# A change to a kernel

A Trainium2 kernel in Tile. Each change is traced through the code before it is run; then its result is given, and at the end why.

## The inputs

From the reference program:

~~~python
D_MODEL = 1024
BATCH = 1
SEQ = 256
DEPTH = 2
D_FF = 2816
NORM_EPS = 1e-6
NSA_HEADS = 8
NSA_KV_HEADS = 2
NSA_GROUP = NSA_HEADS // NSA_KV_HEADS
NSA_HEAD_DIM = 64
CMP_BLOCK = 32
CMP_STRIDE = 16
SEL_BLOCK = 64
SEL_TOPK = 16
WINDOW = 512
Q_BLOCK = 128
ROPE_THETA = 10000.0
FORCE_SCORE = 1e4
SSD_HEADS = 16
SSD_HEAD_DIM = 64
SSD_D_INNER = SSD_HEADS * SSD_HEAD_DIM
SSD_GROUPS = 2
SSD_STATE = 128
SSD_CONV = 4
SSD_CHUNK = 128
SSD_NORM_EPS = 1e-5
RWKV_HEAD_DIM = 64
RWKV_HEADS = D_MODEL // RWKV_HEAD_DIM
DECAY_LORA = 64
AAA_LORA = 64
GATE_LORA = 160
RWKV_GN_EPS = 64e-5
N_EVEN = (DEPTH + 1) // 2
N_ODD = DEPTH // 2
NSA_Q_W = NSA_HEADS * NSA_HEAD_DIM
NSA_KV_W = NSA_KV_HEADS * NSA_HEAD_DIM
SSD_XBC = SSD_D_INNER + 2 * SSD_GROUPS * SSD_STATE
IN_SPLITS = (NSA_Q_W, NSA_KV_W, NSA_KV_W, NSA_KV_W, NSA_KV_W, NSA_KV_W, NSA_KV_W,
             NSA_HEADS * 3, SSD_D_INNER, SSD_XBC, SSD_HEADS)
IN_WIDTH = sum(IN_SPLITS)
MIX_OUT_WIDTH = NSA_Q_W + SSD_D_INNER
def setup_inputs(seed=0):
    out = dict(first_inputs(seed))
    for name, value in second_inputs(seed + 1).items():
        if name != "x":
            out[name + "_2"] = value
    return out
def setup_inputs(seed=0):
    import zlib
    import numpy as np
    out = dict(_drawn_inputs(seed))
    spreads = {}
    factors = {'a_cmp_pe_k': 8.0,
     'a_cmp_pe_v': 8.0,
     'c_w1': 8.0,
     'c_w2': 8.0,
     'c_ln_b': 3.984,
     'norm_g_2': 6.185,
     'lam_q2_2': 8.0,
     'subln_g_2': 8.0,
     'final_g_2': 2.672}
    for name, (base, spread) in spreads.items():
        noise = np.random.default_rng([zlib.crc32(name.encode()), seed]).standard_normal(out[name].shape)
        drawn = base * np.exp(spread * noise) if base else spread * noise
        out[name] = __import__('jax').numpy.asarray(drawn.astype(out[name].dtype))
    for name, factor in factors.items():
        out[name] = (out[name] * factor).astype(out[name].dtype)
    return out
~~~

## The kernel

This version passes the check below. Parts that the changes do not touch are left out, as marked.

~~~python
import itertools
import math
from contextlib import ExitStack
import numpy as np
import concourse.bass as bass
import concourse.tile as tile
from concourse import mybir
F32 = mybir.dt.float32
FR = mybir.dt.float32r
BF = mybir.dt.bfloat16
I32 = mybir.dt.int32
AF = mybir.ActivationFunctionType
OP = mybir.AluOpType
AX = mybir.AxisListType.X
PSUM = bass.MemoryType.PSUM
T = 256
D = 1024
TM = T + 16
F = 2816
KT = D // 128
FT = F // 128
EPS = 1e-6
def _tables():
# ... lines 24 to 55 left out
    c["hcos"] = np.tile(np.cos(ang2), (4, 1))
# ... lines 57 to 61 left out
CTAB = _tables()
PACKS = {
# ... lines 64 to 68 left out
def consts():
    return {f"c_{p}": np.ascontiguousarray(np.concatenate([CTAB[k] for k in ks], 1)) for p, ks in PACKS.items()}
SHARED = {"qr0", "qr1", "kr0", "kr1", "ropeA", "ropeB", "P", "PT", "R", "E", "yt", "xds", "xd", "state", "ecs", "sq", "zs", "vbd", "yh", "yl"}
UW, NRAW, NHL = 1024, 3, 4
# ... lines 73 to 76 left out
class Net:
    def __init__(self, ctx, tc, a):
# ... lines 79 to 81 left out
        self.const = ctx.enter_context(tc.tile_pool(name="const", bufs=1))
        self.io = ctx.enter_context(tc.tile_pool(name="io", bufs=1))
        self.wp = ctx.enter_context(tc.tile_pool(name="wp", bufs=1))
        self.sm = ctx.enter_context(tc.tile_pool(name="sm", bufs=4))
        self.ps = ctx.enter_context(tc.tile_pool(name="ps", bufs=1, space=PSUM))
        self.n = 0
        self.x = [self.io.tile([128, D], F32, name=f"x{t}") for t in range(2)]
# ... lines 89 to 92 left out
    def load_pack(self, p, pool):
        w = sum(CTAB[k].shape[1] for k in PACKS[p])
        t = pool.tile([128, w], F32, name=self.nm("cp"), tag=f"cp{p}")
        self.nc.sync.dma_start(t, self.a[f"c_{p}"])
        o = 0
        for k in PACKS[p]:
            self.ctab[k] = t[:, o:o + CTAB[k].shape[1]]
            o += CTAB[k].shape[1]
    def c(self, name):
        return self.ctab[name]
    def phase(self, pool, nraw=0, nhl=0, tmp=None):
        self.pool, self.nloc, self.unit = pool, (nraw, nhl), 0
        self.tmp, self.local = tmp, None
        self.background, self.rate = [], 0
    def t512(self, name):
        tag, bufs = self.tmp
        return self.pool.tile([128, 512], F32, name=self.nm(name), tag=tag, bufs=bufs)
    def slot(self, tag, dt, common, local):
        if not local or self.unit % (common + local) < common:
            return self.wp.tile([128, UW], dt, name=self.nm(tag), tag=tag, bufs=common)
        if self.local:
            pool, tag, bufs = self.local
            return pool.tile([128, UW], dt, name=self.nm(tag), tag=tag, bufs=bufs)
        return self.pool.tile([128, UW], dt, name=self.nm(tag), tag="x" + tag, bufs=local)
    def tick(self, n):
        while n and self.background:
            try:
                next(self.background[0])
                n -= 1
            except StopIteration:
                self.background.pop(0)
    def drain(self):
        self.tick(1 << 20)
    def nm(self, s):
        self.n += 1
        return f"{s}_{self.n}"
    def psum_p(self):
        return self.psum("pj", 2)
    def psum(self, tag="at", bufs=4):
        return self.ps.tile([128, 512], F32, name=self.nm(tag), tag=tag, bufs=bufs)
    def tr_psum(self):
        return self.psum("tr", 2)
    def small(self, n, tag, dt=F32, bufs=4):
        return self.sm.tile([128, n], dt, name=self.nm(tag), tag=tag, bufs=bufs)
    def weight(self, src, kt, cols, srcs=None, gain=None):
        nc = self.nc
        raw = self.slot("raw", F32, NRAW, self.nloc[0])
        r = raw[:, : kt * cols].rearrange("p (k c) -> p k c", k=kt)
        for dst, s in srcs(r) if srcs else [(r, src)]:
            nc.sync.dma_start(dst, s)
        out = self.split(r, kt, cols, gain)
        self.tick(self.rate)
        return out
# ... lines 146 to 159 left out
    def mm3(self, out, xh, xl, wh, wl, start, stop, w_stationary=False):
        mm = self.nc.tensor.matmul
        if w_stationary:
            mm(out, wh, xh, start=start, stop=False)
            mm(out, wh, xl, start=False, stop=False)
            mm(out, wl, xh, start=False, stop=stop)
        else:
            mm(out, xh, wh, start=start, stop=False)
            mm(out, xh, wl, start=False, stop=False)
            mm(out, xl, wh, start=False, stop=stop)
    def rsqrt_steps(self, y, i, w, p, v, scalar=False):
        V_ = self.nc.vector
        def yyv():
            if scalar:
                V_.scalar_tensor_tensor(w, y, v, y, op0=OP.mult, op1=OP.mult)
            else:
                V_.tensor_tensor(w, y, y, OP.mult)
                V_.tensor_tensor(w, w, v, OP.mult)
        V_.tensor_single_scalar(i, v.bitcast(I32), 1, op=OP.logical_shift_right)
# ... lines 179 to 185 left out
        V_.scalar_tensor_tensor(y, p, 1.875, y, op0=OP.add, op1=OP.mult)
        return y
    def rsqrt(self, v, n, tag="rs"):
        i = self.small(n, tag + "i", I32, 2)
        y, w, p = (self.small(n, tag + c, F32, 2) for c in "ywp")
        return self.rsqrt_steps(y, i, w, p, v, n == 1)
    def rstd_of(self, src, n, eps, tag):
        nc = self.nc
        v = self.small(1, tag + "v", F32, 2)
        if n == 2:
            nc.vector.scalar_tensor_tensor(v, src[:, 0:1], eps, src[:, 1:2], op0=OP.add, op1=OP.add)
        else:
            nc.vector.tensor_scalar(v, src, eps, None, op0=OP.add)
        return self.rsqrt(v, 1, tag)
    def load_const(self):
        nc, a = self.nc, self.a
        for t in range(2):
            nc.sync.dma_start(self.x[t], a["x"][0, t * 128:(t + 1) * 128, :])
        gn = self.const.tile([120, 128], F32, name="gn")
        nc.sync.dma_start(gn[0:96], a["norm_gains"].rearrange("l i (k p) -> (l i k) p", p=128))
        nc.sync.dma_start(gn[96:112], a["norm_g_2"].rearrange("l (k p) -> (l k) p", p=128))
        nc.sync.dma_start(gn[112:120], a["subln_g_2"].rearrange("l (k p) -> (l k) p", p=128))
        p = self.tr_psum()
        nc.tensor.transpose(p[:, :120], gn, self.ident[:120, :120])
        self.gT = self.const.tile([128, 120], F32, name="gT")
        nc.vector.tensor_copy(self.gT, p[:, :120])
    def gain(self, layer, i, k):
        c = (layer * 6 + i) * 8 + k
        return self.gT[:, c:c + 1]
    def rstd_x(self, t):
        nc = self.nc
        ss = self.small(2, f"fss{t}", F32, 2)
        for j in range(2):
            junk = self.io.tile([128, 512], BF, name=self.nm("junk"), tag="junk", bufs=1)
            nc.scalar.activation(junk, self.x[t][:, j * 512:(j + 1) * 512], AF.Square, scale=D ** -0.5, accum_out=ss[:, j:j + 1])
        return self.rstd_of(ss, 2, EPS, f"frs{t}")
# ... lines 222 to 238 left out
    def xT(self, t, layer, i, norm=False):
        nc = self.nc
        if t == 0:
            self.xh = self.io.tile([128, KT, 272], FR, name=self.nm("xh"), tag="xh", bufs=1)
            self.xl = self.io.tile([128, KT, 272], FR, name=self.nm("xl"), tag="xl", bufs=1)
        c = slice(t * 128, (t + 1) * 128)
        def evac(k, p):
            g = self.gain(layer, i, k)
            nc.scalar.activation(self.xh[:, k, c], p, AF.Copy, scale=g)
            nc.vector.scalar_tensor_tensor(self.xl[:, k, c], p, g, self.xh[:, k, c], op0=OP.mult, op1=OP.subtract)
        self.transposed(t, self.rstd_x(t) if norm else None, evac)
    def residual(self, t, banks, layer, i, c):
        nc = self.nc
        ss = self.small(2, "rss", F32, 2)
        hg = [self.t512("hg") for _ in range(2)]
        for j in range(2):
            junk = self.io.tile([128, 512], BF, name=self.nm("junk"), tag="junk", bufs=1)
            nc.scalar.activation(junk, banks[j], AF.Square, scale=D ** -0.5, accum_out=ss[:, j:j + 1])
            nc.vector.scalar_tensor_tensor(hg[j], banks[j], c, self.gb[j], op0=OP.mult, op1=OP.mult)
        r = self.rstd_of(ss, 2, EPS, "res")
        for j in range(2):
            s = slice(j * 512, (j + 1) * 512)
            nc.vector.scalar_tensor_tensor(self.x[t][:, s], hg[j], r, self.x[t][:, s], op0=OP.mult, op1=OP.add)
    def load_gain(self, layer, i):
        self.gb = [self.t512("gb") for _ in range(2)]
        for j in range(2):
            self.nc.sync.dma_start(self.gb[j], self.a["norm_gains"][layer, i, j * 512:(j + 1) * 512].partition_broadcast(128))
    def ffn_pre(self, layer, which):
        gi = 0 if which == 1 else 4
        def pre(t):
            self.xT(t, layer, gi)
            if t == 0:
                self.rstd = [None, None]
            self.rstd[t] = self.rstd_x(t)
        return pre
    def ffn(self, layer, which, nxt):
# ... lines 275 to 279 left out
        with tc.tile_pool(name=self.nm("ffn"), bufs=1) as fp:
# ... lines 281 to 283 left out
            for c in range(6):
                w = 512 if c < 5 else 256
                nt = w // 128
                hth.append(fp.tile([128, nt, T], FR, name=self.nm("hth"), tag=f"hth{c}"))
                htl.append(fp.tile([128, nt, T], FR, name=self.nm("htl"), tag=f"htl{c}"))
# ... lines 289 to 293 left out
                def load(i, u):
                    units[i, u] = self.weight((wg, wu)[i][:, u * kq:(u + 1) * kq, cs], kq, w)
                def run(i, t, k):
                    h, l = units[i, k // kq]
                    tk = slice(t * 128, (t + 1) * 128)
                    self.mm3((gp, up)[i][t][:, :w], self.xh[:, k, tk], self.xl[:, k, tk], h[:, k % kq, :], l[:, k % kq, :], k == 0, k == KT - 1)
# ... lines 300 to 313 left out
                for t in range(2):
                    s = fp.tile([128, 512], F32, name=self.nm("s"), tag="s", bufs=2)
# ... lines 316 to 326 left out
    def chmajor(self, xi, w, nct, evac, n=T):
        for b in range(nct // 2):
            units = [self.weight(w[:, u * 4:(u + 1) * 4, b * 256:(b + 1) * 256], 4, 256) for u in range(2)]
            bank = self.psum_p()
            for q in range(2):
                for k in range(KT):
                    h, l = xi(k)
                    wh, wl = units[k // 4]
                    cs = slice(q * 128, (q + 1) * 128)
                    self.mm3(bank[:, q * 256:(q + 1) * 256], h, l, wh[:, k % 4, cs], wl[:, k % 4, cs], k == 0, k == KT - 1, True)
            evac(b * 2, bank.rearrange("p (q c) -> p q c", q=2))
# ... lines 338 to 354 left out
        def run(k, t, j):
            h, l = units[k]
            tk = slice(t * 128, (t + 1) * 128)
            js = slice(j * 512, (j + 1) * 512)
            xh, xl = xi(k)
            self.mm3(banks[t][j], xh[:, tk], xl[:, tk], h[:, 0, js], l[:, 0, js], k == 0, k == nk - 1)
# ... lines 361 to 394 left out
    def rope_tok(self, pool, out, src, t, off, dims):
# ... lines 396 to 399 left out
        def b(x, extra):
            for _ in range(extra):
                x = x[:, None]
            return x
        tot = int(np.prod(dims))
        A = pool.tile([128, 512], F32, name=self.nm("ropeA"), tag="t2k", bufs=N2K)
        B = pool.tile([128, 512], F32, name=self.nm("ropeB"), tag="t2k", bufs=N2K)
# ... lines 407 to 421 left out
    def m0_pre(self, t):
        self.xT(t, 0, 2, norm=True)
    def mixer0(self, nxt):
# ... lines 425 to 427 left out
        mp = self.ctx2.enter_context(tc.tile_pool(name=self.nm("m0"), bufs=1))
        self.phase(mp, 1, 2, ("t2k", N2K))
        self.load_pack("a", mp)
        def tile_(shape, tag, dt=F32, bufs=1):
            if tag in SHARED:
                tag, bufs = "t2k", N2K
            return mp.tile(shape, dt, name=self.nm(tag), tag=tag, bufs=bufs)
# ... lines 435 to 464 left out
        kbd = tile_([128, 2, 2, T], "kbd")
        nc.gpsimd.memset(kbd, 0.0)
        V = tile_([128, 2, 2, 128], "V")
        gates = tile_([128, 2, 24], "gates")
# ... lines 469 to 509 left out
        def evac_x(ct, bv):
            cb = tile_([128, 2, 259], "cb", bufs=2)
            nc.gpsimd.memset(cb[:, :, 0:3], 0.0)
            nc.scalar.copy(cb[:, :, 3:259], bv)
            for q in range(2):
                c = ct + q
                nc.scalar.activation(xc[:, c, :], bv[:, q, :], AF.Identity, scale=cw[:, 36 + c:37 + c], bias=cbias[:, c:c + 1])
                for i in range(3):
                    nc.vector.scalar_tensor_tensor(xc[:, c, :], cb[:, q, i:i + 256], cw[:, i * 12 + c:i * 12 + c + 1], xc[:, c, :], op0=OP.mult, op1=OP.add)
        oTh = tile_([128, 4, T], "oTh", FR)
        oTl = tile_([128, 4, T], "oTl", FR)
        S = {}
        def attention():
            prep = self.ssd_decays(mp, dtr, pb[:, 1, :], S)
            for _ in self.nsa(mp, kcb, vbd, qT, kbd, V, gates, oTh, oTl, S):
                next(prep, None)
                yield
            yield from prep
        self.background, self.rate = [attention()], 2
        self.chmajor(xi, win[:, :, 2328:3864], 12, evac_x)
# ... lines 530 to 539 left out
        def evac_z(ct, bv):
            nc.scalar.activation(zs[ct // 2], bv, AF.Silu, bias=zero)
# ... lines 542 to 545 left out
        ones = tile_([128, 128], "ones")
        nc.gpsimd.memset(ones, 1.0)
        yh, yl = [], []
        def gated(t):
# ... lines 550 to 582 left out
        def wrows(k, r):
            if k < 4:
                return [(r[v * 64:(v + 1) * 64], wa[v, :, k:k + 1, :]) for v in range(2)]
            return [(r, wb[:, k - 4:k - 3, :])]
        def xo(k, t):
            if k < 4:
                return oTh[:, k, t * 128:(t + 1) * 128], oTl[:, k, t * 128:(t + 1) * 128]
            i = t * 2 + (k - 4) // 4
            return yh[i][:, k % 4, :], yl[i][:, k % 4, :]
# ... lines 592 to 598 left out
    def keys(self, p, kbd, i, t):
        for v in range(2):
            r = slice(v * 64, (v + 1) * 64)
            self.nc.scalar.copy(kbd[r, i, v, t * 128:(t + 1) * 128], p[r, 128 * (i + 1):128 * (i + 2)])
    def compress(self, mp, lhs, w2):
        nc, a = self.nc, self.a
        mm = nc.tensor.matmul
        def tile_(shape, tag, dt=F32, bufs=1):
            return mp.tile(shape, dt, name=self.nm(tag), tag=tag, bufs=bufs)
        kcb = tile_([128, 32], "kcb")
        nc.gpsimd.memset(kcb, 0.0)
        vbd = tile_([128, 8, 64], "vbd")
        for i, n in enumerate("kv"):
            w1 = self.wp.tile([128, 16, 64], F32, name=self.nm("w1"), tag="raw", bufs=NRAW)
# ... lines 613 to 634 left out
    def nsa(self, mp, kcb, vbd, qT, kbd, V, gates, oTh, oTl, S):
        nc, a, tc = self.nc, self.a, self.tc
        mm = nc.tensor.matmul
        def tile_(shape, tag, dt=F32, bufs=1):
            if tag in SHARED:
                tag, bufs = "t2k", N2K
            return mp.tile(shape, dt, name=self.nm(tag), tag=tag, bufs=bufs)
# ... lines 642 to 652 left out
        for t in range(2):
# ... lines 654 to 671 left out
            pcT.append(pc)
            yield
        for t in range(2):
            nk = t + 1
            tk = slice(t * 128, (t + 1) * 128)
            oT = self.psum()
            for br in range(2):
                P = []
                mx = self.small(8, "mx")
                sm = self.small(8, "sm")
                W = nk * 128
                hpb = 512 // W
                for u in range(8 // hpb):
# ... lines 685 to 707 left out
                    S["last"] = pt[:, hpb - 1, 0:1]
                    yield
                for kb in range(nk):
                    PT = []
# ... lines 712 to 721 left out
                    for v in range(2):
                        mm(oT[v * 64:(v + 1) * 64, :], V[:, kb, br, v * 64:(v + 1) * 64], PT[v], start=br == 0 and kb == 0, stop=False)
                    yield
            for j in range(4):
                mm(oT[:, j * 128:(j + 1) * 128], vbd[:, 2 * j:2 * j + 2, :].rearrange("p v d -> p (v d)"), pcT[t], start=False, stop=j == 3)
            ov = oT.rearrange("p (j c) -> p j c", j=4)
            nc.scalar.activation(oTh[:, :, tk], ov, AF.Copy)
            nc.vector.tensor_tensor(oTl[:, :, tk], ov, oTh[:, :, tk], OP.subtract)
            yield
    def softplus(self, x, n, sgn=1.0):
        nc = self.nc
# ... lines 733 to 750 left out
    def ssd_decays(self, mp, dtr, a_log, S):
        nc = self.nc
        mm = nc.tensor.matmul
        def tile_(shape, tag, dt=F32, bufs=1):
            if tag in SHARED:
                tag, bufs = "t2k", N2K
            return mp.tile(shape, dt, name=self.nm(tag), tag=tag, bufs=bufs)
# ... lines 758 to 765 left out
        S["ds"] = tile_([128, 16], "ds")
        yield
        for c in range(2):
            for q in range(4):
                h0 = q * 4
                R = tile_([128, 4, 128], "R", bufs=2)
# ... lines 772 to 776 left out
                if c == 0:
                    nc.vector.tensor_copy(S["ds"][:, h0:h0 + 4], E[:, :, 127])
                yield
        for g in range(2):
            S["ecs", g] = ecs = tile_([128, 4, 128], "ecs")
# ... lines 782 to 787 left out
            nc.scalar.activation(ecs, bank.rearrange("p (i l) -> p i l", i=4), AF.Exp)
            yield
    def ssd(self, mp, xc, dsk, S, c):
        nc = self.nc
        mm = nc.tensor.matmul
        def tile_(shape, tag, dt=F32, bufs=1):
            if tag in SHARED:
                tag, bufs = "t2k", N2K
            return mp.tile(shape, dt, name=self.nm(tag), tag=tag, bufs=bufs)
# ... lines 797 to 804 left out
        for g in range(2):
# ... lines 806 to 809 left out
            nc.vector.tensor_tensor(xd[g], p.rearrange("p (h e) -> p h e", h=8), S["dt"][:, c, g * 8:(g + 1) * 8, None].to_broadcast([128, 8, 64]), OP.mult)
            yield
        if c == 0:
            Bt = tile_([128, 2, 128], "Bt")
# ... lines 814 to 817 left out
        for g in range(2):
            yd = self.psum()
            for q in range(2):
                E = S["E", c, g * 2 + q]
                nc.vector.tensor_tensor(E, E, cbm[:, g:g + 1, :].to_broadcast([128, 4, 128]), OP.mult)
                for i in range(4):
                    h = q * 4 + i
                    mm(yd[(h % 2) * 64:(h % 2) * 64 + 64, (h // 2) * 128:(h // 2 + 1) * 128], xd[g][:, h, :], E[:, i, :], start=True, stop=True)
            yield
            if c == 1:
                yo = self.psum()
# ... lines 829 to 836 left out
            if c == 1:
                nc.vector.tensor_tensor(xc[:, g * 4:(g + 1) * 4, tk], xc[:, g * 4:(g + 1) * 4, tk], yt, OP.add)
            yield
            if c == 0:
                xs = tile_([128, 8, 64], "xds")
# ... lines 842 to 845 left out
                nc.scalar.copy(S["state", g], bank.rearrange("p (h e) -> p h e", h=8))
                yield
    def dbg(self, name, t):
        pass
    def m1_pre(self, t):
        nc = self.nc
        if t == 0:
            self.hp1 = self.io.tile([128, KT, 257], F32, name=self.nm("hp"), tag="xh", bufs=1)
            nc.gpsimd.memset(self.hp1[:, :, 0:1], 0.0)
        def evac(k, p):
            nc.scalar.activation(self.hp1[:, k, 1 + t * 128:129 + t * 128], p, AF.Copy, scale=self.gain(1, 2, k))
        self.transposed(t, self.rstd_x(t), evac)
    def mixer1(self, nxt):
        nc, a, tc = self.nc, self.a, self.tc
        mm = nc.tensor.matmul
        V_, S_ = nc.vector, nc.scalar
        KAP = float(np.exp(-0.5))
        mp = self.ctx2.enter_context(tc.tile_pool(name=self.nm("m1"), bufs=1))
        dp = self.ctx2.enter_context(tc.tile_pool(name=self.nm("m1d"), bufs=1, space=bass.MemoryType.DRAM))
        self.phase(mp, 0, 0, ("r2k", NR2))
        def tile_(shape, tag, dt=F32, bufs=1):
            return mp.tile(shape, dt, name=self.nm(tag), tag=tag, bufs=bufs)
        def s4(shape, name, dt=F32):
            return mp.tile(shape, dt, name=self.nm(name), tag="t4k", bufs=N4K)
        def s2(shape, name, dt=F32):
            return mp.tile(shape, dt, name=self.nm(name), tag="r2k", bufs=NR2)
        def s8(shape, name):
            return mp.tile(shape, F32, name=self.nm(name), tag="t8k", bufs=2)
        wv = lambda n: a[n][0].rearrange("(k p) c -> p k c", p=128)
        prow = s2([96, 128], "prow")
        nc.sync.dma_start(prow[0:48], a["c_mu"][0].rearrange("i (k p) -> (i k) p", p=128))
        for i, n in enumerate(("c_a0", "c_k_k", "c_k_a", "c_ln_g", "c_ln_b")):
            nc.sync.dma_start(prow[48 + 8 * i:56 + 8 * i], a[n][0].rearrange("(k p) -> k p", p=128))
# ... lines 879 to 885 left out
        a0, k_k, k_a, ln_g, ln_b, r_k, ka1 = (par[:, 48 + 8 * i:56 + 8 * i] for i in range(7))
        w2 = s4([65, D], "w2")
        nc.sync.dma_start(w2[0:64], a["c_w2"][0])
        nc.sync.dma_start(w2[64:65], a["c_w0"])
        a2 = s4([128, D], "a2")
        nc.sync.dma_start(a2[64:128], a["c_a2"][0])
        self.load_pack("b", mp)
# ... lines 893 to 899 left out
        xx = self.io.tile([128, KT, T], F32, name=self.nm("xx"), tag="xl", bufs=1)
        lraw = self.wp.tile([128, KT, 128], F32, name=self.nm("lraw"), tag="raw", bufs=NRAW)
# ... lines 902 to 904 left out
        lmu = self.wp.tile([128, KT, 128], F32, name=self.nm("lmu"), tag="raw", bufs=NRAW)
# ... lines 906 to 909 left out
        for i in range(2):
            for q in range(2):
                ks = slice(q * 4, q * 4 + 4)
                src = hp[:, ks, 1:257]
                if i == 1:
                    src = xx[:, ks, :]
                    V_.tensor_tensor(src, hp[:, ks, 0:256], hp[:, ks, 1:257], OP.subtract)
                hi, lo = s4([128, 4, T], "sh", FR), s4([128, 4, T], "sl", FR)
                S_.activation(hi, src, AF.Copy)
                V_.tensor_tensor(lo, src, hi, OP.subtract)
# ... lines 920 to 922 left out
        ua = tile_([128, T], "ua")
        nc.gpsimd.memset(uT[64:65, :], 1.0)
        S_.activation(uT[0:64, :], bank[0:64, 0:T], AF.Tanh)
        S_.copy(ua[64:128, :], bank[64:128, 0:T])
        def mix(i):
            out = []
            def steps():
                for q in range(2):
                    hi, lo = s4([128, 4, T], "mh", FR), s4([128, 4, T], "ml", FR)
                    out.append((hi, lo))
                    for c in range(2):
                        f = s2([128, 2, T], "mf")
                        for k in range(2):
                            kk = q * 4 + c * 2 + k
                            V_.scalar_tensor_tensor(f[:, k, :], xx[:, kk, :], mu[:, i * 8 + kk:i * 8 + kk + 1], hp[:, kk, 1:257], op0=OP.mult, op1=OP.add)
                        cs = slice(c * 2, c * 2 + 2)
                        S_.activation(hi[:, cs], f, AF.Copy)
                        V_.tensor_tensor(lo[:, cs], f, hi[:, cs], OP.subtract)
                        yield
            return (lambda k: (out[k // 4][0][:, k % 4, :], out[k // 4][1][:, k % 4, :])), steps()
        def run(gen):
            for _ in gen:
                pass
# ... lines 946 to 948 left out
        for t in range(2):
            s = s4([128, D], "sg")
            for j in range(2):
                bank = self.psum()
                mm(bank, uT[0:65, t * 128:(t + 1) * 128], w2[:, j * 512:(j + 1) * 512], start=True, stop=True)
                S_.activation(s[:, j * 512:(j + 1) * 512], bank, AF.Sigmoid)
            sg.append(s)
        at = [s4([128, 4, T], "at") for _ in range(2)]
        km = [s4([128, 4, T], "km") for _ in range(2)]
        E1 = [s4([128, 4, 2, 129], "E1") for _ in range(2)]
        xr, gr = mix(0)
        def rates():
            for hb in range(4):
# ... lines 962 to 965 left out
                for q in range(2):
                    ct = hb * 2 + q
                    S_.activation(at[ct // 4][:, ct % 4, :], bank[:, q * 256:(q + 1) * 256], AF.Sigmoid, bias=a0[:, ct:ct + 1])
                    S_.activation(km[ct // 4][:, ct % 4, :], at[ct // 4][:, ct % 4, :], AF.Identity, scale=k_a[:, ct:ct + 1], bias=ka1[:, ct:ct + 1])
                yield
            for hf in range(2):
                Em = s4([128, 4, 2, 128], "Em")
                for c in range(4):
                    ct = hf * 4 + c
# ... lines 975 to 979 left out
                    S_.activation(Em[:, c], bv[:, :, 1:129], AF.Exp, scale=KAP)
                    yield
                e = Em.rearrange("p c t l -> p c (t l)")
                V_.tensor_tensor(at[hf], at[hf], e, OP.mult)
                V_.tensor_tensor(km[hf], km[hf], e, OP.mult)
                yield
            yield from gr
        kt = [s4([128, 4, T], "kt") for _ in range(2)]
        ssb = self.psum()
        def evac_k(ct, bv):
            S_.copy(kt[ct // 4][:, ct % 4:ct % 4 + 2, :], bv)
            sq = s2([128, 2, T], "sq")
            for q in range(2):
                S_.activation(sq[:, q, :], bv[:, q, :], AF.Square, scale=k_k[:, ct + q:ct + q + 1])
                for t in range(2):
                    c = t * 16 + (ct + q) * 2
                    mm(ssb[:, c:c + 2], sq[:, q, t * 128:(t + 1) * 128], hsel, start=True, stop=True)
# ... lines 997 to 999 left out
        def selection():
            x = s2([8, 512], "sel")
            V_.tensor_copy(x.rearrange("p (h e) -> p h e", h=8), self.ident[0:8, 0:8, None].to_broadcast([8, 8, 64]))
            return x
# ... lines 1004 to 1012 left out
        rnT = s2([8, 2, T], "rnT")
        S_.copy(rnT, p[:8].rearrange("p (f t) -> p f t", f=2))
        At = [s4([128, 4, T], "At") for _ in range(2)]
        def padded(src):
            out = []
            for pr in range(2):
                rs = slice(pr * 64, pr * 64 + 64)
                out.append(s4([128, 4, T], "pad"))
                nc.gpsimd.memset(out[pr][64 - pr * 64:128 - pr * 64], 0.0)
                S_.copy(out[pr][rs], src[rs])
            return out
        nB, kp = [], []
        ND = s8([128, 32, 64], "ND")
        N12b = s4([128, 16, 64], "N12")
        sD = dp.tile([4, 32, 32, 32], F32, name=self.nm("sD"), tag="sD")
        sX = dp.tile([4, 32, 32, 32], F32, name=self.nm("sX"), tag="sX")
        sT = dp.tile([4, 32, 32, 32], F32, name=self.nm("sT"), tag="sT")
        for hf in range(2):
            for c in range(0, 4, 2):
                p = self.tr_psum()
                for q in range(2):
                    ct = hf * 4 + c + q
                    mm(p[:, q * 256:(q + 1) * 256], sel[:, (c + q) * 128:(c + q + 1) * 128], rnT[:, hf], start=True, stop=True)
                for q in range(2):
                    ct = hf * 4 + c + q
                    V_.scalar_tensor_tensor(At[hf][:, c + q, :], kt[hf][:, c + q, :], k_k[:, ct:ct + 1], p[:, q * 256:(q + 1) * 256], op0=OP.mult, op1=OP.mult)
            V_.scalar_tensor_tensor(at[hf], At[hf], -1.0, at[hf], op0=OP.mult, op1=OP.mult)
            nB.append(padded(at[hf]))
            for t in range(2):
                kk1 = At[hf][:, :, t * 128:(t + 1) * 128]
                V_.tensor_tensor(kk1, kk1, E1[hf][:, :, t, 0:128], OP.mult)
            for t in range(2):
                tk = slice(t * 128, (t + 1) * 128)
                for pr in range(2):
                    bank = self.psum()
                    for c in range(4):
                        mm(bank[:, c * 128:(c + 1) * 128], nB[hf][pr][:, c, tk], At[hf][:, c, tk], start=True, stop=True)
                    bv = bank.rearrange("p (c t) -> p c t", c=4)
                    u0 = hf * 8 + pr * 4
                    for b in range(2):
                        bs = slice(b * 64, b * 64 + 64)
                        S_.copy(ND[bs, t * 16 + u0:t * 16 + u0 + 4, :], bv[bs, :, bs])
                    S_.copy(N12b[t * 64:t * 64 + 64, u0:u0 + 4, :], bv[0:64, :, 64:128])
        for b in range(4):
            bs = slice(b * 32, b * 32 + 32)
            nc.gpsimd.dma_start(sD[b].rearrange("u s t -> s u t"), ND[bs, :, (b % 2) * 32:(b % 2) * 32 + 32])
        for hf in range(2):
            V_.tensor_tensor(kt[hf], kt[hf], km[hf], OP.mult)
        LX = s8([128, 2, 32, 32], "LX")
        EL, XE = LX[:, 0], LX[:, 1]
        nc.gpsimd.memset(XE, 0.0)
        nc.gpsimd.memset(XE.rearrange("p s t -> p (s t)")[:, 0:1024:33], 1.0)
        tmp = tile_([128, 256], "etmp")
        def inverses():
            nc.gpsimd.dma_start(EL, sD.rearrange("b u s t -> (b u) s t"))
            for t in range(31, 0, -1):
                w = 32 - t
                tv = tmp[:, 0:t * w].rearrange("p (s w) -> p s w", s=t)
                V_.tensor_tensor(tv, EL[:, 0:t, t:t + 1].to_broadcast([128, t, w]), XE[:, t:t + 1, t:32].to_broadcast([128, t, w]), OP.mult)
                V_.tensor_tensor(XE[:, 0:t, t:32], XE[:, 0:t, t:32], tv, OP.add)
                yield
        Rt = [s4([128, 4, T], "Rt") for _ in range(2)]
        def evac_r(ct, bv):
            hf, c = ct // 4, ct % 4
            bvt = bv.rearrange("p q (t l) -> p q t l", t=2)
            for t in range(2):
                V_.tensor_tensor(Rt[hf][:, c:c + 2, t * 128:(t + 1) * 128], bvt[:, :, t, :], E1[hf][:, c:c + 2, t, 1:129], OP.mult)
        xv, gv = mix(3)
        self.background, self.rate = [gv, inverses()], 1
        self.chmajor(xr, wv("c_w_r"), 8, evac_r)
        scs = self.small(8, "scs")
        for hf in range(2):
            V_.reciprocal(scs[:, hf * 4:hf * 4 + 4], E1[hf][:, :, 1, 0])
            V_.tensor_tensor(scs[:, hf * 4:hf * 4 + 4], scs[:, hf * 4:hf * 4 + 4], E1[hf][:, :, 0, 128], OP.mult)
        for hf in range(2):
            kp.append(padded(kt[hf]))
        VT = [s4([128, 4, T], "VT") for _ in range(2)]
        def evac_v(ct, bv):
            S_.copy(VT[ct // 4][:, ct % 4:ct % 4 + 2, :], bv)
        self.rate = 3
        self.chmajor(xv, wv("c_w_v"), 8, evac_v)
        self.drain()
        V_.tensor_copy(EL, XE.rearrange("p s t -> p t s"))
        nc.gpsimd.dma_start(sX.rearrange("b u s t -> (b u) s t"), XE)
        nc.gpsimd.dma_start(sT.rearrange("b u s t -> (b u) s t"), EL)
        xg, gg = mix(5)
        run(gg)
        lg = [self.weight(wv("c_g1")[:, u * 4:u * 4 + 4, :], 4, 160) for u in range(2)]
        gTa, gTb = s2([128, T], "gTa"), s2([128, T], "gTb")
        g2a, g2b = (self.wp.tile([128, D], F32, name=self.nm("g2"), tag="raw", bufs=NRAW) for _ in range(2))
        for x in (gTb, g2b):
            for r0, r1 in ((32, 64), (64, 128)):
                nc.gpsimd.memset(x[r0:r1], 0.0)
        nc.sync.dma_start(g2a, a["c_g2"][0, 0:128])
        nc.sync.dma_start(g2b[0:32], a["c_g2"][0, 128:160])
        for c0, n, dst in ((0, 128, gTa), (128, 32, gTb)):
            bank = self.psum_p()
            for k in range(KT):
                h, l = xg(k)
                wh, wl = lg[k // 4]
                self.mm3(bank[:n, 0:T], h, l, wh[:, k % 4, c0:c0 + n], wl[:, k % 4, c0:c0 + n], k == 0, k == KT - 1, True)
            S_.activation(dst[:n], bank[:n, 0:T], AF.Sigmoid)
        Vc = [s4([128, D], "Vc") for _ in range(2)]
        for t in range(2):
            for hf in range(2):
# ... lines 1118 to 1122 left out
        for ct in range(0, 8, 2):
# ... lines 1124 to 1129 left out
            V_.tensor_tensor(P2[hf][:, c:c + 2, :], VT[hf][:, c:c + 2, :], bank.rearrange("p (q c) -> p q c", q=2), OP.mult)
        P1 = [s4([128, 4, T], "P1") for _ in range(2)]
        for hb in range(4):
            bank = self.psum_p()
# ... lines 1134 to 1142 left out
        def ui(t, h):
            hf, c, pr = h // 8, (h % 8) // 2, h % 2
            return hf * 8 + pr * 4 + c
        def pairs(t, hf, L, R, m, out):
            tk = slice(t * 128, (t + 1) * 128)
            for pr in range(2):
                bank = self.psum_p()
                bv = bank.rearrange("p (c t) -> p c t", c=4)
                for c in range(4):
                    mm(bv[:, c], L[hf][pr][:, c, tk], R[hf][:, c, tk], start=True, stop=True)
                V_.tensor_tensor(out[:, pr], bv, m2[:, m:m + 1, :].to_broadcast([128, 4, 128]), OP.mult)
            return out
# ... lines 1155 to 1158 left out
        def sw(name):
            return self.wp.tile([128, 2, 4, 128], F32, name=self.nm(name), tag=next(wtag), bufs=NHL)
        def drive(t, hf):
            KA = pairs(t, hf, kp, At, 0, sw("KA"))
            bank = self.psum_p()
            for i, c, pr in hds:
                mm(bank[:, i * 64:(i + 1) * 64], KA[:, pr, c, :], v(t, hf, i), start=True, stop=True)
            Rs[t, hf] = s2([128, 512], "Rs")
            S_.copy(Rs[t, hf], bank)
        for hf in range(2):
            drive(0, hf)
        for hf in range(2):
            KR[0, hf] = pairs(0, hf, kp, Rt, 1, sw("KR"))
            MB[0, hf] = pairs(0, hf, nB, Rt, 1, sw("MB"))
        X64 = s8([128, 32, 64], "X64")
        T32 = s4([128, 32, 32], "T32")
        nc.gpsimd.memset(X64, 0.0)
        for b in (0, 2, 1, 3):
            if b % 2 == 0:
                nc.gpsimd.dma_start(T32[b * 32:b * 32 + 32], sT[b].rearrange("u s t -> s u t"))
            nc.gpsimd.dma_start(X64[b * 32:b * 32 + 32, :, (b % 2) * 32:(b % 2) * 32 + 32], sX[b].rearrange("u s t -> s u t"))
        for t in range(2):
            us = slice(t * 16, t * 16 + 16)
            U = s2([128, 16, 32], "U")
            for b in range(2):
                lo, hi = slice(b * 64, b * 64 + 32), slice(b * 64 + 32, b * 64 + 64)
                bank = self.psum()
                bv = bank.rearrange("p (u s) -> p u s", u=16)
                for u in range(16):
                    mm(bv[hi, u, :], ND[lo, t * 16 + u, 32:64], T32[lo, t * 16 + u, :], start=True, stop=True)
                S_.copy(U[hi], bv[hi])
                bank = self.psum()
                bv = bank.rearrange("p (u s) -> p u s", u=16)
                for u in range(16):
                    mm(bv[lo, u, :], U[hi, u, :], X64[hi, t * 16 + u, 32:64], start=True, stop=True)
                V_.tensor_copy(X64[lo, us, 32:64], bv[lo])
        N12 = [N12b[0:64], s4([64, 16, 64], "N12")]
        nc.gpsimd.dma_start(N12[1], N12b[64:128])
        S1 = [s2([128, 4, 2, 64], "S1") for _ in range(2)]
        for hf in range(2):
            nc.gpsimd.memset(S1[hf], 0.0)
        Y = {}
        sel = selection()
        def chain(t, hf):
            tk = slice(t * 128, (t + 1) * 128)
            rs_ = Rs[t, hf]
            if t == 0:
                BK = sw("BK").rearrange("p m c e -> p m (c e)")
                Bt, Kt = BK[:, 0], BK[:, 1]
                for src, dst in ((nB, Bt), (kp, Kt)):
                    for pr in range(2):
                        p = self.tr_psum()
# ... lines 1211 to 1214 left out
            else:
# ... lines 1216 to 1218 left out
                V_.tensor_tensor(rs_, rs_, bank, OP.add)
                yield
            SA = s2([128, 512], "SA")
            bank = self.psum()
            lo, hi = slice(0, 64), slice(64, 128)
            for i, c, pr in hds:
                es = slice(i * 64, (i + 1) * 64)
                mm(bank[lo, es], X64[lo, t * 16 + ui(t, hf * 8 + i), :], rs_[lo, es], start=True, stop=True)
            S_.copy(SA[lo], bank[lo])
            yield
            for i, c, pr in hds:
                es = slice(i * 64, (i + 1) * 64)
                mm(bank[hi, es], N12[t][:, ui(t, hf * 8 + i), :], SA[lo, es], start=True, stop=True)
            V_.tensor_tensor(rs_[hi], rs_[hi], bank[hi], OP.add)
            yield
            bank = self.psum()
            for i, c, pr in hds:
                es = slice(i * 64, (i + 1) * 64)
                mm(bank[hi, es], X64[hi, t * 16 + ui(t, hf * 8 + i), :], rs_[hi, es], start=True, stop=True)
            S_.copy(SA[hi], bank[hi])
            yield
            if t == 0:
                stb = self.psum()
# ... lines 1242 to 1246 left out
                for pr in range(2):
                    rs = slice(pr * 64, pr * 64 + 64)
                    V_.tensor_tensor(S1[hf][rs, :, pr, :], stb[rs, 0:256].rearrange("p (c e) -> p c e", c=4), scs[rs, hf * 4:hf * 4 + 4, None].to_broadcast([64, 4, 64]), OP.mult)
                yield
            yb = self.psum()
            for c in range(4):
# ... lines 1253 to 1255 left out
                for M, W in ((KR, None), (MB, SA)):
                    for pr in range(2):
                        i = c * 2 + pr
                        L = v(t, hf, i) if W is None else W[:, i * 64:(i + 1) * 64]
                        mm(o[pr * 64:pr * 64 + 64], L, M[t, hf][:, pr, c, :], start=t == 0 and W is None, stop=W is not None)
            Y[t, hf] = yb
        yh, yl = ([s4([128, 4, T], "y", FR) for _ in range(2)] for _ in range(2))
        def finish(t, hf):
            tk = slice(t * 128, (t + 1) * 128)
# ... lines 1265 to 1285 left out
        def both(t):
            gs = [chain(t, hf) for hf in range(2)]
            while gs:
                for g in list(gs):
                    try:
                        next(g)
                    except StopIteration:
                        gs.remove(g)
        both(0)
        big = [self.io.tile([128, 2, 2, 4, 128], F32, name=self.nm("KB"), tag=t, bufs=1) for t in ("xh", "xl")]
# ... lines 1296 to 1325 left out
    def hy_pre(self, t):
        nc, a = self.nc, self.a
        V_, S_ = nc.vector, nc.scalar
        if t == 0:
            self.hT = self.io.tile([128, KT, TM], F32, name=self.nm("hT"), tag="xh", bufs=1)
            hx = self.io.tile([128, KT * 272], F32, name=self.nm("hx"), tag="xl", bufs=1)
            self.rb0, meta, self.ones = hx[:, 1024:1024 + TM], hx[:16, 0:1024], hx[:, 1536:1664]
            nc.sync.dma_start(meta, a["meta_tokens_2"])
            nc.gpsimd.memset(self.ones, 1.0)
            p = self.tr_psum()
            for k in range(KT):
                nc.tensor.transpose(p[:, k * 16:(k + 1) * 16], meta[:, k * 128:(k + 1) * 128], self.ident[:16, :16])
            V_.tensor_copy(self.hT[:, :, 0:16], p[:, 0:128].rearrange("p (k c) -> p k c", k=8))
            ss = self.small(2, "fss0", F32, 2)
            nc.gpsimd.memset(ss, 0.0)
            for j in range(2):
                junk = self.io.tile([128, 512], BF, name=self.nm("junk"), tag="junk", bufs=1)[:16]
# ... lines 1343 to 1352 left out
    def bcast(self, r, n, c0):
        nc = self.nc
        dg = self.small(128, "dg", F32, 2)
        nc.vector.tensor_scalar(dg[:n, :n], self.ident[:n, :n], r[:n], None, op0=OP.mult)
        p = self.tr_psum()
        nc.tensor.matmul(p[:, :n], self.ones[:n], dg[:n, :n], start=True, stop=True)
        nc.scalar.copy(self.rb0[:, c0:c0 + n], p[:, :n])
    def hybrid_setup(self):
        nc, a, tc = self.nc, self.a, self.tc
        V_, S_ = nc.vector, nc.scalar
        hpool = self.hp_ = self.ctx2.enter_context(tc.tile_pool(name=self.nm("hyb"), bufs=1))
        def tile_(shape, tag, dt=F32, bufs=1):
            return hpool.tile(shape, dt, name=self.nm(tag), tag=tag, bufs=bufs)
# ... lines 1366 to 1392 left out
        for pr in range(2):
            nc.gpsimd.memset(self.kbd[64 - pr * 64:128 - pr * 64, :, pr, :], 0.0)
    def hybrid(self, layer, out):
        nc, a, tc = self.nc, self.a, self.tc
        mm = nc.tensor.matmul
        V_, S_ = nc.vector, nc.scalar
        hpool = self.hp_
        def tile_(shape, tag, dt=F32, bufs=1):
            return hpool.tile(shape, dt, name=self.nm(tag), tag=tag, bufs=bufs)
# ... lines 1402 to 1415 left out
        def proj(c0, n, evac, t0=0):
            units = [self.weight(win[:, u * 4:(u + 1) * 4, c0:c0 + n], 4, n) for u in range(2)]
            for q in range((n + 127) // 128):
                w = min(128, n - q * 128)
                bank = self.psum_p()
                for k in range(KT):
                    wh, wl = units[k // 4]
                    cs = slice(q * 128, q * 128 + w)
                    self.mm3(bank[:w, t0:TM], xh[:, k, t0:], xl[:, k, t0:], wh[:, k % 4, cs], wl[:, k % 4, cs], k == 0, k == KT - 1, True)
                evac(q, bank[:w, t0:TM])
# ... lines 1426 to 1431 left out
        def evac_v0(q, b):
            vraw.append(tile_([128, TM], "vraw", bufs=4))
            S_.copy(vraw[-1], b)
        def values(w, c, vt):
            p = self.tr_psum()
            for i, (t0, n) in enumerate(kblk):
                nc.tensor.transpose(p[:n, i * 128:(i + 1) * 128], vt[:, t0:t0 + n], self.ident)
            cs = slice(c * 128, (c + 1) * 128)
            S_.copy(Vt[:, w, 1:3, cs], p[:, 128:384].rearrange("p (i c) -> p i c", i=2))
            S_.copy(Vt[:16, w, 0, cs], p[:16, 0:128])
# ... lines 1442 to 1452 left out
        def rope(bank, outs, t0):
            sw = tile_([128, TM], "sw", bufs=2)[:, t0:]
            for q in range(4):
                o = (q ^ 1) * 32
                S_.copy(sw[q * 32:(q + 1) * 32], bank[o:o + 32])
            A = tile_([128, TM], "ra", bufs=2)[:, t0:]
            V_.tensor_tensor(A, bank, cosr[:, t0:], OP.mult)
            V_.tensor_tensor(sw, sw, sinr[:, t0:], OP.mult)
            for rs, dst in outs:
                V_.tensor_tensor(dst[rs], A[rs], sw[rs], OP.add)
        lo, hi, al = slice(0, 64), slice(64, 128), slice(0, 128)
        def evac_q(c):
            return lambda q, b: rope(b, [(al, qT[:, c + q, q0:])], q0)
        def evac_k(c):
            return lambda q, b: rope(b, [(lo, kbd[:, c + q, 0, :]), (hi, kbd[:, c + q, 1, :])], 0)
        def evac_fq(c):
            return lambda q, b: V_.tensor_tensor(qT[:, c + q, q0:], b, rb[:, q0:], OP.mult)
        def evac_fk(c):
            def f(q, b):
                V_.tensor_tensor(kbd[lo, c + q, 0, :], b[lo], rb[lo], OP.mult)
                V_.tensor_tensor(kbd[hi, c + q, 1, :], b[hi], rb[hi], OP.mult)
            return f
        def evac_v(w, c):
            def f(q, b):
                vt = tile_([128, TM], "vT", bufs=2)
                V_.tensor_tensor(vt, b, rb, OP.mult)
                values(w, c + q, vt)
            return f
        NC = []
        def decays():
# ... lines 1483 to 1486 left out
            fx = tile_([128, 24], "fx")
            nc.gpsimd.memset(fx, 0.0)
            for i, (t0, n) in enumerate(toks):
                nc.tensor.transpose(p[:n, i * 8:i * 8 + 8], lg[:, t0:t0 + n], self.ident[:8, :8])
# ... lines 1491 to 1502 left out
        def scores(o, s, t0, n, k1):
            w, ct, j = s // 8, s // 2, s % 2
            mm(o[:, 0:k1], qT[:, ct, t0:t0 + n], kbd[:, ct, j, 0:k1], start=True, stop=False)
            if w:
                for x in NC:
                    mm(o[:, 0:k1], self.sel[:, s - 8, :n], x[:, 0:k1], start=False, stop=False)
            mm(o[:, k1 - n:k1], self.idb[:n, :n], self.negb[:n, :n], start=False, stop=True)
        def first_rows(w):
# ... lines 1511 to 1526 left out
            PT = tile_([16, 8, 16], "PAT", bufs=2)
# ... lines 1528 to 1532 left out
        def probs(s, r):
# ... lines 1534 to 1536 left out
            P = tile_([128, 416], "P", bufs=5)
# ... lines 1538 to 1545 left out
        def unit(w, c, PT):
            ct = w * 4 + c
            r = [self.small(2, "ur") for _ in range(2)]
            P = [probs(ct * 2 + j, r[j]) for j in range(2)]
# ... lines 1550 to 1591 left out
        PT = None if last else first_rows(0)
# ... lines 1593 to 1612 left out
        PT = None if last else first_rows(1)
# ... lines 1614 to 1616 left out
        def evac_z(c):
            def f(q, b):
                z = zs[c + q] = tile_([128, TM], "z", bufs=8)
                V_.tensor_tensor(z[:, q0:], b, rb[:, q0:], OP.mult)
                S_.activation(z[:, q0:], z[:, q0:], AF.Silu)
            return f
# ... lines 1623 to 1645 left out
        def run(k, t, j):
            h, l = units[k]
            tk = slice(16 + t * 128, 144 + t * 128)
            js = slice(j * 512, (j + 1) * 512)
            self.mm3(banks[t][j], yh[:, k, tk], yl[:, k, tk], h[:, 0, js], l[:, 0, js], k == 0, k == KT - 1)
            if k == 0:
                for i in range(4):
                    mm(banks[t][j][:, i * 128:(i + 1) * 128], hT[:, j * 4 + i, tk], self.ident, start=False, stop=False)
# ... lines 1654 to 1659 left out
        for t in range(2):
# ... lines 1661 to 1664 left out
            for j in range(2):
                junk = self.io.tile([128, 512], BF, name=self.nm("junk"), tag="junk", bufs=1)
# ... lines 1667 to 1672 left out
    def rsqrt_wide(self, tile_, v, tag, q0=0):
        i = tile_([128, TM], "ri", I32)[:, q0:]
        y, w, p = tile_([128, TM], tag)[:, q0:], tile_([128, TM], "rw")[:, q0:], tile_([128, TM], "rp")[:, q0:]
        return self.rsqrt_steps(y, i, w, p, v[:, q0:])
def build(tc, a, out):
    with ExitStack() as ctx:
# ... lines 1679 to 1683 left out
        n.ffn(0, 1, n.m0_pre)
        with ExitStack() as n.ctx2:
            n.mixer0(n.ffn_pre(0, 2))
        n.ffn(0, 2, n.ffn_pre(1, 1))
        n.ffn(1, 1, n.m1_pre)
        with ExitStack() as n.ctx2:
            n.mixer1(n.ffn_pre(1, 2))
        n.ffn(1, 2, n.hy_pre)
        with ExitStack() as n.ctx2:
            n.hybrid_setup()
            for layer in range(2):
                n.hybrid(layer, out[0])
def kernel(**inputs):
# ... lines 1697 to 1700 left out
    for name, v in {**inputs, **consts()}.items():
        v = np.ascontiguousarray(v)
        arrays[f"in_{name}_dram"] = v
        args[name] = nc.dram_tensor(f"in_{name}_dram", v.shape, mybir.dt.from_np(v.dtype), kind="ExternalInput").ap()
    out = nc.dram_tensor("out_0_dram", (1, T, D), F32, kind="ExternalOutput").ap()
# ... lines 1706 to 1710 left out
~~~

## The check

Each version is built for the chip and then run in the instruction-level simulator with its race detector on. The run must end, and the outputs must be finite and agree with the reference within bounds. A version can fail by a data race, a semaphore race, a deadlock, NaN or inf, wrong values, a read of memory that it has not written, or a refusal by the build. The simulator fills memory that was never written with NaN and refuses most reads of bytes that still belong to an earlier tile. Tile gives a tile its slot at its first write; tiles of one tag take their slots in the order in which the code first writes them, while other ready work may be reordered; a deadlock over slots is found when the kernel is built. The race detector takes semaphore waits and drains, with what follows from them, as order. Queue order serves between TensorE's matmuls and transposes, except in the row-tile case below; on another engine it does not order a compute instruction's write after an earlier compute instruction's read, whatever the distance. It also counts as data races, when nothing orders them, two engines on one PSUM bank and 32-partition quadrant, reads included; two matmuls from different row tiles of one tiling mode into one bank and quadrant; and two Pool instructions in which different Q7 cores both read or both write the same 16 partitions, the cores being counted from each operand's start partition. A wait on an engine's compute instruction covers its earlier compute instructions. Most reads of SBUF or PSUM bytes last written under another tensor's name are refused, padding included.

## Change 1, to the kernel above

~~~diff
--- before.py
+++ after.py
@@ -861,7 +861,6 @@
         V_, S_ = nc.vector, nc.scalar
         KAP = float(np.exp(-0.5))
         mp = self.ctx2.enter_context(tc.tile_pool(name=self.nm("m1"), bufs=1))
-        dp = self.ctx2.enter_context(tc.tile_pool(name=self.nm("m1d"), bufs=1, space=bass.MemoryType.DRAM))
         self.phase(mp, 0, 0, ("r2k", NR2))
         def tile_(shape, tag, dt=F32, bufs=1):
             return mp.tile(shape, dt, name=self.nm(tag), tag=tag, bufs=bufs)
@@ -1024,9 +1023,6 @@
         nB, kp = [], []
         ND = s8([128, 32, 64], "ND")
         N12b = s4([128, 16, 64], "N12")
-        sD = dp.tile([4, 32, 32, 32], F32, name=self.nm("sD"), tag="sD")
-        sX = dp.tile([4, 32, 32, 32], F32, name=self.nm("sX"), tag="sX")
-        sT = dp.tile([4, 32, 32, 32], F32, name=self.nm("sT"), tag="sT")
         for hf in range(2):
             for c in range(0, 4, 2):
                 p = self.tr_psum()
@@ -1053,9 +1049,6 @@
                         bs = slice(b * 64, b * 64 + 64)
                         S_.copy(ND[bs, t * 16 + u0:t * 16 + u0 + 4, :], bv[bs, :, bs])
                     S_.copy(N12b[t * 64:t * 64 + 64, u0:u0 + 4, :], bv[0:64, :, 64:128])
-        for b in range(4):
-            bs = slice(b * 32, b * 32 + 32)
-            nc.gpsimd.dma_start(sD[b].rearrange("u s t -> s u t"), ND[bs, :, (b % 2) * 32:(b % 2) * 32 + 32])
         for hf in range(2):
             V_.tensor_tensor(kt[hf], kt[hf], km[hf], OP.mult)
         LX = s8([128, 2, 32, 32], "LX")
@@ -1064,7 +1057,10 @@
         nc.gpsimd.memset(XE.rearrange("p s t -> p (s t)")[:, 0:1024:33], 1.0)
         tmp = tile_([128, 256], "etmp")
         def inverses():
-            nc.gpsimd.dma_start(EL, sD.rearrange("b u s t -> (b u) s t"))
+            for b in range(4):
+                bs = slice(b * 32, b * 32 + 32)
+                V_.transpose(out=EL[bs].rearrange("u s t -> u t s"), in_=ND[bs, :, (b % 2) * 32:(b % 2) * 32 + 32].rearrange("s u t -> s t u"))
+            yield
             for t in range(31, 0, -1):
                 w = 32 - t
                 tv = tmp[:, 0:t * w].rearrange("p (s w) -> p s w", s=t)
@@ -1092,9 +1088,15 @@
         self.rate = 3
         self.chmajor(xv, wv("c_w_v"), 8, evac_v)
         self.drain()
-        V_.tensor_copy(EL, XE.rearrange("p s t -> p t s"))
-        nc.gpsimd.dma_start(sX.rearrange("b u s t -> (b u) s t"), XE)
-        nc.gpsimd.dma_start(sT.rearrange("b u s t -> (b u) s t"), EL)
+        X64 = ND
+        T32 = s4([128, 32, 32], "T32")
+        for b in (1, 3):
+            nc.gpsimd.memset(X64[b * 32:b * 32 + 32, :, 0:32], 0.0)
+        for b in (0, 2, 1, 3):
+            bs = slice(b * 32, b * 32 + 32)
+            if b % 2 == 0:
+                V_.transpose(out=T32[bs].rearrange("t u s -> t s u"), in_=XE[bs])
+            V_.transpose(out=X64[bs, :, (b % 2) * 32:(b % 2) * 32 + 32].rearrange("s u t -> s t u"), in_=XE[bs].rearrange("u s t -> u t s"))
         xg, gg = mix(5)
         run(gg)
         lg = [self.weight(wv("c_g1")[:, u * 4:u * 4 + 4, :], 4, 160) for u in range(2)]
@@ -1170,13 +1172,6 @@
         for hf in range(2):
             KR[0, hf] = pairs(0, hf, kp, Rt, 1, sw("KR"))
             MB[0, hf] = pairs(0, hf, nB, Rt, 1, sw("MB"))
-        X64 = s8([128, 32, 64], "X64")
-        T32 = s4([128, 32, 32], "T32")
-        nc.gpsimd.memset(X64, 0.0)
-        for b in (0, 2, 1, 3):
-            if b % 2 == 0:
-                nc.gpsimd.dma_start(T32[b * 32:b * 32 + 32], sT[b].rearrange("u s t -> s u t"))
-            nc.gpsimd.dma_start(X64[b * 32:b * 32 + 32, :, (b % 2) * 32:(b % 2) * 32 + 32], sX[b].rearrange("u s t -> s u t"))
         for t in range(2):
             us = slice(t * 16, t * 16 + 16)
             U = s2([128, 16, 32], "U")
@@ -1193,7 +1188,7 @@
                     mm(bv[lo, u, :], U[hi, u, :], X64[hi, t * 16 + u, 32:64], start=True, stop=True)
                 V_.tensor_copy(X64[lo, us, 32:64], bv[lo])
         N12 = [N12b[0:64], s4([64, 16, 64], "N12")]
-        nc.gpsimd.dma_start(N12[1], N12b[64:128])
+        nc.scalar.dma_start(N12[1], N12b[64:128])
         S1 = [s2([128, 4, 2, 64], "S1") for _ in range(2)]
         for hf in range(2):
             nc.gpsimd.memset(S1[hf], 0.0)
~~~

### Trace

1. The hunks, in order:
 - `dp`, the DRAM pool, goes.
 - `sD`, `sX`, `sT` go.
 - The four Pool DMAs from `ND` to `sD` go.
 - `inverses()` starts with four `V_.transpose` from `ND` to `EL` and an added `yield`, in place of one DMA.
 - After `self.drain()`, the copy XE→EL and the DMAs to `sX`, `sT` go. `X64 = ND`, `T32` (tag t4k), two Pool memsets and six transposes come in.
 - The old `X64` (tag t8k, bufs 2), old `T32`, full memset and six DMAs go.
 - The `N12[1]` DMA moves from the Pool queue to the Activation queue.

2. Left-over names. Printed uses of `sD`, `sX`, `sT`, `dp` are all in the removed lines. The left-out lines of `mixer1` cannot be checked for them, so nothing rests on those.

3. First transpose, indices. VectorE transposes independent 32×32 blocks.
 - For b=0, the input is `ND[0:32, :, 0:32]` viewed "s t u". Per partition s, t is the outer dim and u (32 long) the inner. Block t holds rows s, columns u.
 - The output is `EL[0:32]` viewed "u t s". Block t holds rows u, columns s.
 - So EL[u, s, t] = ND[s, u, t].
 - The old path gave sD[0,u,s,t] = ND[s,u,t], then EL[(0 u),s,t] = sD[0,u,s,t]. Equal.
 - For b=3, partitions are 96:128 and columns 32:64, since b%2=1. The old slice was the same.
 - Both views are [32,32,32] fp32, in SBUF, at a quadrant start, with three dims. For legality the Trainium skill gives 32×32 blocks, both dims multiples of 32, SBUF to SBUF. It does not state a dtype limit or how a three-dim pattern is cut, so the reading along flat free order stays an assumption.

4. Are all source bytes written? The `S_.copy(ND[bs, t * 16 + u0:t * 16 + u0 + 4, :], ...)` lines cover u0 = 0, 4, 8, 12 for t = 0, 1, so u = 0..31. They also cover both 64-partition halves and 64 columns. `ND` is full. The four transposes fill all 128 partitions × 1024 of `EL`, and the 31 steps read only after that.

5. Generator and order. `self.background, self.rate = [gv, inverses()], 1` precedes the r projection, which calls `weight` 8 times. `gv` yields four times before it ends; the following ticks run `inverses`. It now yields 32 times instead of 31. The v projection gives 8×3 ticks, and `self.drain()` finishes any rest. The transposes are traced after the `ND` writes and before step t=31. Each later step carries `XE` from the previous one, as before.

6. T32 indices. The input is `XE[bs]`, [u, s, t], where block s has rows u, columns t. The output `T32[bs]` viewed "t s u" has block s with rows t, columns u. So T32[t,u,s] = XE[u,s,t]. The old path: EL = XE with s and t exchanged, sT = EL, and T32[s,u,t] = sT[u,s,t] = XE[u,t,s]. Renaming gives the same array. It is filled for b = 0, 2, partitions 0:32 and 64:96. The reads are `T32[lo, ...]` with lo = 0:32 and 64:96, so they match.

7. X64 indices. The input is viewed "u t s", where block t has rows u, columns s. The output viewed "s t u" has block t with rows s, columns u. So X64[s, u, off+t] = XE[u,s,t], with off = 0 for even b and 32 for odd. The old DMAs gave exactly that.

8. Does the alias destroy data of `ND` still needed? The remaining printed reader is `ND[lo, t * 16 + u, 32:64]`, lo even quadrants. Writes to the alias before it:
 - memset on odd quadrants, columns 0:32;
 - transposes on even quadrants, columns 0:32;
 - transposes on odd quadrants, columns 32:64.
 None touches even quadrants, columns 32:64. Each (t, b) pass reads that block for its 16 u, and only later runs `V_.tensor_copy(X64[lo, us, 32:64], bv[lo])` on the same rows and u. For t=0, u 0:16 is overwritten; t=1 reads u 16:32. The block is intact at each read.

9. Is the former zero fill missed? Old `X64` zeros survived only in odd quadrants, columns 0:32, because even quadrants, columns 32:64 were overwritten by that copy before `chain`. The new memsets, b = 1 and 3, cover partitions 32:64 and 96:128, columns 0:32, u 0:32. `X64[lo, ...]` with lo = 0:64 then sees the same 64×64 matrices.

10. Waits removed and replaced. The removed DMAs carried waits through DRAM. Now `XE` written by VectorE is read by VectorE, a same-engine read-after-write. The skill states that this needs a semaphore; Tile tracks it from the accesses. The write of `ND` after the transposes in `inverses` read it is a write-after-read on one engine. The chain EL→tmp→XE waits on later VectorE instructions, which covers those reads. The memset on Pool writes odd quadrants' columns 0:32. Even if the tracker sees them as overlapping `ND`'s reads, that adds only a wait.

11. Pool cores. Memsets start at partitions 32 and 96, over disjoint partitions. Does another Pool instruction write the same 16 partitions with different cores? `ND` is written by ScalarE and VectorE otherwise, and the old Pool-written `X64` no longer exists. The `XE` memsets, also on Pool, are in `LX` and start at partition 0. No pair inside this tile, but with the `XE` memsets different cores write the same 16 partitions, so the new memsets and those need an order between them.

12. VectorE hazards. Each transpose has one SBUF input, so the two-input quadrant hang needs nothing here. The steps' `tensor_tensor` inputs both start at partition 0.

13. Slots of t8k. Before: `ND`, `LX`, `X64` over two slots. Now there are only `ND` and `LX`, so no wait remains.

14. Slots of t4k: `T32` is now first written before mix(5). Does the longer life block the tag? `N4K` is left out, so counts are compared with the passing version.
 - Old point at r: At 2, nB 4, N12 1, Rt 2, xr 4, xv 4, E1 2, kt 2 = 21.
 - New point after v: At 2, nB 4, N12 1, Rt 2, kp 4, VT 2, T32 1, kt 2 = 18. With mix(5)'s 4, it is 22.
 - After xg goes: Vc 2, 20, and P2 2 more if from this tag. kt then goes and P1 2 comes, 20.
 - The old version at N12's second tile held 13+2+2+2+1+1 = 21. If E1 lived on, both versions gain two.
 The highest new point, 22, is one above the highest old point counted, 21. The printed lines show no cycle.

15. `nc.scalar.dma_start(N12[1], N12b[64:128])`: a plain fp32 copy, no cast, so HWDGE is legal. `N12b` is written by ScalarE and the wait is traced by Tile. The first reader is `chain` at t=1.

16. Weighing. Every index map agrees with the one it replaces, the alias keeps the live quarter of `ND`, and the zero quarter is restored. The riskiest access is the alias `X64 = ND`, closed by the read of `ND[lo, ..., 32:64]` preceding `tensor_copy` in each pass. The remaining doubt is how the builder treats fp32 three-dim transposes, a refusal or a different block order. The forecast is a pass.

Verdict before the run: it passes the check (chance of passing: 82 in 100).

### Result

The version passed the check.

## Why change 1 passed

A near version deadlocked:

~~~text
DeadlockException: Deadlock detected!
Tile X64_1586_8272 (needed by I-8274, InstMemset from kernel.py::1093) is waiting for a slot of tag 't8k' of pool 'm1_1379' (bufs=2); all of that tag's slots are held by LX_1511_7657, ND_1493_7551.
Tile whi_1748_9211 (needed by I-9213, InstActivation from kernel.py::154) is waiting for a slot of tag 'whi' of pool 'wp' (bufs=4); all of that tag's slots are held by BK_1668_8725, KR_1638_8515, KR_1644_8541, whi_1745_9205.
Tile raw_1756_9227 (needed by I-9228, InstDMACopy from kernel.py::142) is waiting for a slot of tag 'raw' of pool 'wp' (bufs=3); all of that tag's slots are held by raw_1747_9209, raw_1750_9215, raw_1753_9221.
[cut]
~~~

From that version to this one:

~~~diff
--- before.py
+++ after.py
@@ -1089,7 +1089,8 @@
         self.chmajor(xv, wv("c_w_v"), 8, evac_v)
         self.drain()
-        X64 = s8([128, 32, 64], "X64")
+        X64 = ND
         T32 = s4([128, 32, 32], "T32")
-        nc.gpsimd.memset(X64, 0.0)
+        for b in (1, 3):
+            nc.gpsimd.memset(X64[b * 32:b * 32 + 32, :, 0:32], 0.0)
         for b in (0, 2, 1, 3):
             bs = slice(b * 32, b * 32 + 32)
~~~

The most breakable spot is tag `t8k`, allocated by `s8` with bufs=2. `ND` and `LX` hold both slots. The transposes that fill `X64` read `XE`, part of `LX`, and the loop matmuls still read `ND[lo, t * 16 + u, 32:64]`.

`X64 = ND` asks for no third slot. It is safe because the two memsets and six transposes leave even quadrants, columns 32:64, alone, and each pass reads that block before `V_.tensor_copy(X64[lo, us, 32:64], bv[lo])`. The memsets restore the one quarter where zeros are needed.

The near version has `X64 = s8([128, 32, 64], "X64")` instead. Its message names that tile, needed by I-8274 (InstMemset), waiting for `t8k` slots held by LX_1511_7657 and ND_1493_7551. `LX` is released only after transposes that write `X64`; `ND` only after the last loop matmuls, whose PSUM tiles are first written after one that a matmul reading `X64` fills, and tiles of one tag are first written in code order. The `whi` and `raw` waits are likely consequences.

The original also had three `t8k` tiles. There `XE` and `EL` went to `sX` and `sT` by DMA, so `LX` could be released before `X64` was first written. The slot rule comes from the code's bufs=2 and the message.

The trace in hindsight. Steps 8 and 13 decided it: the live quarter of `ND` survives, and `t8k` has just two tiles in the printed lines. Recounted: 32 yields, six transposes, and t4k sums of 21, 18, 22, 20, 20 and 21 hold for the printed tiles. Step 13 noted that the wait goes, without tracing that a separate `X64` would now be circular. Step 14 rested on the left-out `N4K`, on left-out allocations ("if from this tag") and on the unseen life of `E1`; step 2 on unseen uses of the removed names; step 3 on an assumed block order. The pass settles these for builder and simulator: the fp32 three-dim transposes are accepted and give right values, and the slots suffice. Their behaviour on a chip is not run.

To carry over. When DRAM staging is replaced by direct on-chip transposes, check whether the source tile now stays live until the destination is written, and count the tag's slots at that first write. If the destination aliases a live tile, map the blocks still to be read against every new write.
